# A change to a kernel

A Trainium2 kernel in raw Bass. Each change is traced through the code before it is run; then its result is given, and at the end why.

## The inputs

From the reference program:

~~~python
D_MODEL = 1024
BATCH = 1
SEQ = 256
DEPTH = 2
HEAD_DIM = 64
N_HEADS_A = D_MODEL // (2 * HEAD_DIM)
N_HEADS_B = D_MODEL // (2 * HEAD_DIM)
N_HEADS_C = D_MODEL // (2 * HEAD_DIM)
A_WIDTH = N_HEADS_A * HEAD_DIM
B_WIDTH = N_HEADS_B * HEAD_DIM
HYB_IN = 3 * A_WIDTH + 3 * B_WIDTH + N_HEADS_B
DIFF_QK = 2 * N_HEADS_C * HEAD_DIM
DIFF_V = N_HEADS_C * 2 * HEAD_DIM
D_FF = 2816
CONV_WIDTH = 3
ROPE_THETA = 10000.0
DILATED_PATTERNS = ((128, 1), (512, 4), (2048, 16))
BLOCK_Q = 128
NORM_EPS = 1e-6
SUBLN_EPS = 1e-5
N_EVEN = (DEPTH + 1) // 2
N_ODD = DEPTH // 2
CHUNK = 64
Q_BLOCK = 128
EPS = 1e-6
A_HEADS = 8
A_NOPE = 64
A_ROPE = 32
A_VDIM = 64
A_QLORA = 256
A_KVLORA = 128
B_HEADS = 4
B_DIM = 64
POOL_WINDOWS = (2, 4, 8, 16)
POOL_CH = 64
A_WIDTH_2 = A_HEADS * A_VDIM
B_WIDTH_2 = B_HEADS * B_DIM
C_WIDTH = len(POOL_WINDOWS) * POOL_CH
D_MIX = A_WIDTH_2 + B_WIDTH_2 + C_WIDTH
A_IN = A_QLORA + A_KVLORA + A_ROPE
B_IN = 3 * B_WIDTH_2
D_IN = A_IN + B_IN + C_WIDTH
def setup_inputs(seed=0):
    out = dict(first_inputs(seed))
    for name, value in second_inputs(seed + 1).items():
        if name != "x":
            out[name + "_2"] = value
    return out
def setup_inputs(seed=0):
    import zlib
    import numpy as np
    out = dict(_drawn_inputs(seed))
    spreads = {}
    factors = {'q_norm_g_2': 5.3,
     'kv_norm_g_2': 3.049,
     'final_g_2': 21.821,
     'pool_scale_2': 2.824,
     'b_group_2': 15.222}
    for name, (base, spread) in spreads.items():
        noise = np.random.default_rng([zlib.crc32(name.encode()), seed]).standard_normal(out[name].shape)
        drawn = base * np.exp(spread * noise) if base else spread * noise
        out[name] = __import__('jax').numpy.asarray(drawn.astype(out[name].dtype))
    for name, factor in factors.items():
        out[name] = (out[name] * factor).astype(out[name].dtype)
    return out
~~~

## The kernel

This version passes the check below. Parts that the changes do not touch are left out, as marked.

~~~python
import math
import numpy as np
import concourse.bass as bass
from concourse import mybir
from contextlib import ExitStack
F32 = mybir.dt.float32
F32R = mybir.dt.float32r
ALU = mybir.AluOpType
ACT = mybir.ActivationFunctionType
AX = mybir.AxisListType
P = 128
S = 256
NT = S // P
D = 1024
KT = D // P
HD = 64
# ... lines 17 to 24 left out
CH = 2048
RING = 3
# ... lines 27 to 32 left out
MLA_SCALE = float(MLA_QK) ** -0.5
G0W, G1W, G2W = 416, 512, 512
C_FB = 0
C_HYB = 1
C_HYB_OUT = C_HYB + 12
C_FFN = [C_HYB_OUT + 4, 0]
C_DIFF = C_FFN[0] + 3 * NFB
C_DIFF_OUT = C_DIFF + 12
# ... lines 41 to 51 left out
CAP = 64
# ... lines 53 to 85 left out
SMALL, SMALL_N = _columns([
    ("attn_g", 2 * KT), ("ffn_g", 2 * KT), ("norm1_g", 2 * KT), ("norm2_g", 2 * KT), ("c_g", 2 * 3),
    ("subln", 1), ("conv_b", 2 * FT), ("conv_w", 2 * 3 * FT), ("b_f", 1), ("router_b", 2),
    ("pool_scale", 2 * 256), ("lam", 4 * HD), ("pool_w", 2 * 4 * HD)])
CONST, CONST_N = _columns([
    ("ident", P), ("ones", P), ("minus_half", 16), ("upper", P), ("dilated", 384), ("causal", 384), ("chunked", 384),
    ("strict", 384), ("cos_q", NT * HD), ("sin_q", NT * HD), ("cos_k", NT * HD), ("sin_k", NT * HD),
    ("cos_m", NT * 32), ("sin_m", NT * 32), ("pool", 4 * 384), ("iota", 8), ("iota64", 8),
    ("inv_c", 4),
    ("before", P), ("slot", P), ("chunk_of", 24)])
MLA_BANKS = (2, 0)
# ... lines 97 to 103 stand in the diff
    return 2 * (k // 4) + k % 2, k % 4 // 2
T_L0, T_L0O, T_F0, T_L1, T_L1O, T_F1 = range(6)
def t_layer(l, j):
    return 6 + 4 * l + j
def build(nc, x, stream, router, small, const, fgain, out):
    es = ExitStack()
    with es:
        def sb(name, shape, dt=F32):
            return es.enter_context(nc.sbuf_tensor(name, shape, dt))
        def sem(name):
            return es.enter_context(nc.semaphore(name))
        ring_at = -(-nc.sbuf_base // 32) * 32
        raw = sb("raw", [P, RING, CH])
        wh = sb("w_high", [P, RING, CH], F32R)
        wl = sb("w_low", [P, RING, CH], F32R)
        h = sb("residual", [P, NT, D])
        tok_at = -(-nc.sbuf_base // 32) * 32
        tok = sb("tok", [P, NT, D])
        xh_at = -(-nc.sbuf_base // 32) * 32
        xh = sb("x_high", [P, KT, S], F32R)
        xl = sb("x_low", [P, KT, S], F32R)
# ... lines 125 to 144 left out
        rden = sb("rden", [P, 16, NT])
# ... lines 146 to 169 left out
        gain_sub = sb("gain_sub", [P, 1])
# ... lines 171 to 176 left out
        forget_mask = [zm[:, i, :] for i in range(4)] + [a[:, i * 384:(i + 1) * 384] for a in (rope_flat, stick_flat) for i in range(2)]
# ... lines 178 to 209 left out
        router_wh, router_wl = (sb(f"router_{n}", [P, KT * (NG + NE)], F32R) for n in ("high", "low"))
# ... lines 211 to 213 left out
        B = [es.enter_context(nc.psum_tensor(f"bank{i}", [P, 512], F32)) for i in range(8)]
        x_in = [sem(f"x_in{t}") for t in range(NT)]
        head_in, const_in, small_in, fg_in, out_done = map(sem, (
            "const_head_in", "const_in", "small_in", "fg_in", "out_done"))
        half_in = [[sem(f"chunk_in{i}_{part}") for part in range(2)] for i in range(RING)]
        w_high, w_low, chunk_used = map(sem, ("w_high_ready", "w_low_ready", "chunk_used"))
        ssq_ready, rstd_ready, tok_ready = map(sem, ("ssq_ready", "rstd_ready", "tok_ready"))
        pool_step = sem("pool_step")
        t_done, t_high, t_low = map(sem, ("t_done", "t_high_ready", "t_low_ready"))
        h_ready, bank_done = sem("h_ready"), sem("bank_done")
        dve_step, act_step = sem("dve_step"), sem("act_step")
        qk_tok_ready, qk_tr, qkT_ready, v_ready = map(sem, ("qk_tok_ready", "qk_transposed", "qkT_ready", "v_ready"))
        rows_done, fmask_ready = sem("forget_rows_done"), sem("forget_mask_ready")
        f_z, f_neg, f_ln, negc_ready = map(sem, ("forget_z_ready", "forget_neg_ready", "forget_ln_ready", "neg_c_ready"))
        s_done, nm_ready, p_ready, p_tr, pT_ready, pv_done, o_done = map(sem, (
            "scores_done", "neg_max_ready", "probs_ready", "probs_transposed", "probsT_ready", "pv_done", "o_done"))
        hss_ready, hrs_ready, lam_sum, lam_exp = map(sem, ("head_ssq_ready", "head_rstd_ready", "lam_sum", "lam_exp"))
        conv_init, conv_ready, silu_ready, hid_ready, g_high, g_low = map(sem, (
            "conv_init", "conv_ready", "silu_ready", "hid_ready", "hid_high_ready", "hid_low_ready"))
# ... lines 233 to 238 stand in the diff
            "lanes_ready", "places_done", "pick_ready", "turner_ready", "spread_done", "spread_ready", "combine_ready",
            "route_ready"))
        tok_high_ready, tok_low_ready, gx_done, x_even, x_odd = map(sem, (
            "tok_high_ready", "tok_low_ready", "slots_gathered", "slots_even_ready", "slots_odd_ready"))
        ys_half_done, ys_high_ready, ys_ready, sc_done = map(sem, (
            "result_half_done", "result_high_ready", "result_ready", "scatter_done"))
        over_turn = [sem(f"overflow_turn{l}") for l in range(LAYERS)]
        over_in = [sem(f"overflow_chunk_in{l}") for l in range(LAYERS)]
        c_ssq_ready, c_rstd_ready, c_tok_ready, mla_group, mla_q_copied = map(sem, (
            "c_ssq_ready", "c_rstd_ready", "c_tok_ready", "mla_group_done", "mla_q_copied"))
        z_done, na_ready, nexp_ready, ln_ready, sp_ready, cum_done, d_ready, a_ready, spv_done = map(sem, (
            "stick_z_done", "stick_na_ready", "stick_exp_ready", "stick_ln_ready", "stick_sp_ready", "stick_cum_done",
            "stick_d_ready", "stick_a_ready", "stick_pv_done"))
        pool_d, pool_dT, pool_y = map(sem, ("pool_d_done", "pool_dT_ready", "pool_y_done"))
        router_in, router_high, router_low = map(sem, ("router_in", "router_high_ready", "router_low_ready"))
        r_products = sem("router_products_done")
        r_biased, r_done, r_sub, r_exp, r_dif, r_exp2 = map(sem, (
            "router_biased", "router_done", "router_sub_ready", "router_exp_ready", "router_dif_ready", "router_exp2_ready"))
        block = es.enter_context(nc.Block())
        def cs(name, a=0, b=None):
            lo, hi = CONST[name]
            return con[:, lo + a:hi if b is None else lo + b]
# ... lines 261 to 263 left out
        ident = cs("ident")
        @block.sync
        def _(sync):
# ... lines 267 to 273 left out
            for c in range(1, RING):
                for part in range(2):
                    cols = slice(part * CH // 2, (part + 1) * CH // 2)
# ... lines 277 to 279 left out
            def load(c):
# ... lines 281 to 284 left out
                for part in range(2):
                    cols = slice(part * n, part * n + n)
# ... lines 287 to 331 left out
        def _(pool):
# ... lines 333 to 351 left out
            for j in range(8):
                pool.wait_ge(hss_ready, j + 1)
                cols = slice(2 * j, 2 * j + 2)
# ... lines 355 to 376 left out
        def _(act):
# ... lines 378 to 383 left out
            def split(c, off=0):
                u = c % RING
                if S_LAYER[1] <= c < S_LAYER[1] + RING:
                    act.wait_ge(part_used, last_part(RING + u) + 1)
                if c >= RING or not isinstance(off, int):
                    act.wait_ge(chunk_used, off * RING + (c - RING + 1))
                n = WIDTH.get(c, CH) // 2
                for half in range(2):
                    cols = slice(half * n, half * n + n)
                    act.wait_ge(half_in[u][half], (off + c // RING) * 16 + 16)
                    nc.scalar.activation(wh[:, u, cols], raw[:, u, cols], ACT.Copy).then_inc(w_high, 1)
            def rms(additions, by_half=False):
                for i, (t, half) in enumerate(HALVES[by_half]):
                    if additions:
                        act.wait_ge(h_ready, 4 * (additions - 1) + i + 1)
                    elif half == 0:
                        act.wait_ge(x_in[t], 16)
                    cols = slice(half * 512, half * 512 + 512)
                    nc.scalar.activation(tok[:, t, cols], h[:, t, cols], ACT.Square, scale=float(D) ** -0.5,
                                         accum_out=ssq[:, t, half:half + 1]).then_inc(ssq_ready, 1)
            def high(q, dst, gain, free):
                act.wait_ge(chunk_used, free) if free else None
                for k in range(T_TILES[q]):
                    b, at = t_place(k)
                    act.wait_ge(t_done, T_BANK_BASE[q] + b + 1)
# ... lines 409 to 414 stand in the diff
                for t in range(NT):
                    act.wait_ge(qk_tr, 2 * n + t + 1)
                    nc.scalar.activation(dst[0:rows, tile:tile + 4, t * P:(t + 1) * P],
                                         B[6 + t][0:rows, :].rearrange("p (a s) -> p a s", a=4), ACT.Copy)\
                        .then_inc(qkT_ready, 1)
            def copy_v(c, banks, at, src=None):
                act.wait_ge(chunk_used, c + 1)
                for t in range(NT):
                    nc.scalar.activation(v[:, t, at:at + 512], B[banks + t][:, :], ACT.Copy).then_inc(v_ready, 1)
            def softmaxes(first, heads, between=None):
                for a in heads:
                    act.wait_ge(nm_ready, first + a + 1)
                    if a >= 2:
                        act.wait_ge(p_tr, first + a - 1)
                    for t, lo, hi in ((0, 0, 128), (1, 128, 384)):
                        ins = nc.scalar.activation(pr[:, a % 2, lo:hi], sm[:, a % 2, lo:hi], ACT.Exp,
                                                   bias=nmax[:, a, t:t + 1], scale=-1.0,
                                                   accum_out=den[:, a, t:t + 1])
                    ins.then_inc(p_ready, 1)
                    if between is not None:
                        between(a)
            def head_squares(a):
                if a % 2 and a >= 3:
                    j = (a - 3) // 2
                    act.wait_ge(o_done, 16 + 2 * j + 2)
                    for t in range(NT):
                        ins = nc.scalar.activation((rope_a, rope_b)[j // 4][:, t, (j % 4) * P:(j % 4 + 1) * P],
                                                   tok[:, t, j * P:(j + 1) * P], ACT.Square,
                                                   accum_out=hss[:, 2 * j + t:2 * j + t + 1])
                    ins.then_inc(hss_ready, 1)
# ... lines 445 to 456 left out
            def plain(c0, n):
                for c in range(c0, c0 + n):
                    split(c + AHEAD)
            def glu(l):
                c0 = C_FFN[l]
                nc_b, nc_w = SMALL["conv_b"][0] + l * FT, SMALL["conv_w"][0] + l * 3 * FT
                def tile(f, fi, u, c, off, lookahead):
# ... lines 464 to 468 left out
                    nc.scalar.activation(conv[:, u, :], B[4 + u][:, 0:S], ACT.Identity, bias=bcol,
                                         scale=wcol).then_inc(conv_init, 1)
# ... lines 471 to 497 left out
            def moe(l):
# ... lines 499 to 537 left out
                with act.If(overflow):
                    turn_is = over_turn[l]
                    act.wait_ge(turn_is, 2)
                    for k in range(KT):
                        ins = nc.scalar.activation(xg[0][:, k, :], B[k // 2][:, (k % 2) * S:(k % 2 + 1) * S], ACT.Copy,
                                                   scale=ps("norm2_g", l * KT + k, l * KT + k + 1))
# ... lines 544 to 556 left out
            split(C_FB)
            act.wait_ge(small_in, 16)
            high(T_L0, xh, lambda k: ps("attn_g", k, k + 1), 0)
            split(1)
            split(AHEAD)
            act.wait_ge(chunk_used, C_FB + 1)
            nc.scalar.activation(f_w[0], B[2][0:8, 0:S], ACT.Identity,
                                 bias=sml[0:8, SMALL["b_f"][0]:SMALL["b_f"][1]]).then_inc(f_z, 1)
            act.wait_ge(f_neg, 1)
# ... lines 566 to 574 stand in the diff
            glu(0)
            rms(2)
            high(T_L1, xh, lambda k: ps("attn_g", KT + k, KT + k + 1), C_DIFF)
# ... lines 578 to 587 stand in the diff
            glu(1)
            rms(4)
            for l in range(LAYERS):
                c0 = S_LAYER[l]
                rms(5 + 2 * l)
                high(t_layer(l, 0), xh, lambda k: ps("norm1_g", l * KT + k, l * KT + k + 1), c0)
                plain(c0, 2)
                act.wait_ge(chunk_used, c0 + 2)
                for t in range(NT):
                    for j, (a, b) in enumerate(((0, 256), (256, 384))):
# ... lines 598 to 606 left out
                def stick(function, first, n, ready, done, x, **kw):
                    for i in range(first, first + n):
                        act.wait_ge(ready, 4 * l + i + 1)
                        nc.scalar.activation(x[:, i, :], x[:, i, :], function, **kw).then_inc(done, 1)
                def mla_plain(i, at, with_v):
                    first = MLA_BANKS[i % 2]
                    act.wait_ge(*((mla_group, 2 * l + i // 2 + 1) if i % 2 == 0 else (chunk_used, c0 + C_UQ + i // 2 + 1)))
                    act.wait_ge(qk_tr, 2 * (n + at) + 2)
                    for t in range(NT):
                        src = B[first + t][:, 0:512 if with_v else 384].rearrange("p (a d) -> p a d", a=4)
                        if with_v:
                            nc.scalar.activation(v[:, t, 256 * (i % 2):256 * (i % 2) + 256].rearrange("p (a d) -> p a d", a=4),
                                                 src[:, :, HD:2 * HD], ACT.Copy).then_inc(v_ready, 1)
                        nc.scalar.activation(mla_tok[i % 2][:, t, :].rearrange("p (a d) -> p a d", a=4)[:, :, 0:HD],
                                             src[:, :, 0:HD], ACT.Copy).then_inc(mla_q_copied, 1)
# ... lines 622 to 652 left out
                for t in range(NT):
                    nc.scalar.activation(tok_high[:, t, :], tok[:, t, :], ACT.Copy).then_inc(tok_high_ready, 1)
# ... lines 655 to 659 left out
        def _(dve):
            step = [0]
            tt, ts, stt = nc.vector.tensor_tensor, nc.vector.tensor_scalar, nc.vector.scalar_tensor_tensor
            def link(ins):
                step[0] += 1
                ins.then_inc(dve_step, 1)
                dve.wait_ge(dve_step, step[0])
            def split(c, off=0):
                u = c % RING
                if S_LAYER[1] <= c < S_LAYER[1] + RING:
                    dve.wait_ge(part_used, last_part(2 * RING + u) + 1)
                n = WIDTH.get(c, CH) // 2
                for half in range(2):
                    cols = slice(half * n, half * n + n)
                    dve.wait_ge(w_high, off * (2 * RING) + (2 * c + half + 1))
                    tt(wl[:, u, cols], raw[:, u, cols], wh[:, u, cols].bitcast(F32), ALU.subtract).then_inc(w_low, 1)
            def plain(c0, n):
                for c in range(c0, c0 + n):
                    split(c + AHEAD)
            def normed(n):
                dve.wait_ge(rstd_ready, 2 * n + 1)
                ts(tok[:, 0, :], h[:, 0, :], rstd[:, 0:1], None, ALU.mult).then_inc(tok_ready, 1)
                dve.wait_ge(rstd_ready, 2 * n + 2)
                for half in range(2):
                    cols = slice(half * 512, half * 512 + 512)
                    ts(tok[:, 1, cols], h[:, 1, cols], rstd[:, 1:2], None, ALU.mult).then_inc(tok_ready, 1)
            def low(q, dst, hi, gain):
                for k in range(T_TILES[q]):
                    b, at = t_place(k)
# ... lines 689 to 694 stand in the diff
                dve.wait_ge(chunk_used, c + 1)
                for t in range(NT):
                    src = B[banks + t][:, :].rearrange("p (a d) -> p a d", a=8)
                    co = cs(cos, t * HD, (t + 1) * HD).unsqueeze(1).broadcast_to([P, 8, HD])
                    si = cs(sin, t * HD, (t + 1) * HD).unsqueeze(1).broadcast_to([P, 8, HD])
# ... lines 700 to 706 left out
                    tt(qk_tok[:, t, :], rope_a[:, t, :], rope_b[:, t, :], ALU.add).then_inc(qk_tok_ready, 1)
            def scaled(n, c, banks, parts):
                dve.wait_ge(chunk_used, c + 1)
# ... lines 710 to 714 left out
            def attention(first, n, masks, scale, dv, diff, between=None, score_bank=0, turned_bank=6):
# ... lines 716 to 724 left out
                def probs(a):
                    dve.wait_ge(p_tr, first + a + 1)
                    step[0] += 1
                    nc.vector.reciprocal(rden[:, a, :], den[:, a, :]).then_inc(dve_step, 1)
                    if a >= 2:
                        dve.wait_ge(pv_done, first + a - 1)
                    nc.vector.tensor_copy(prT[:, a % 2, :], B[turned_bank + a % 2][:, 0:384]).then_inc(pT_ready, 1)
                    if diff and a % 2:
                        dve.wait_ge(dve_step, step[0])
# ... lines 734 to 749 stand in the diff
                    ins.then_inc(o_done, 1)
                scale_step = {}
                def start():
                    scores(0)
                    scores(1)
                def rest():
                    probs(0)
                    for a in range(n):
# ... lines 758 to 761 left out
                        outputs(a)
                        if between is not None:
                            between(a)
                    dve.wait_ge(o_done, first + n)
                return start, rest
            def head_norms(a):
                if a % 2 and a >= 3:
                    j = (a - 3) // 2
                    dve.wait_ge(hrs_ready, j + 1)
# ... lines 771 to 787 stand in the diff
                for half in range(2):
                    add_bank(0, half, None)
                    add_bank(1, half, c0 + 2 * half + 1)
                    if half == 0 and more:
                        split(c0 + 2 + AHEAD)
            def glu(l):
                c0 = C_FFN[l]
                cw = SMALL["conv_w"][0] + l * 3 * FT
                def tile(f, fi, u, buf):
# ... lines 797 to 807 left out
                    tt(gl[:, buf, u, :], hid[:, u, :], gh[:, buf, u, :].bitcast(F32), ALU.subtract).then_inc(g_low, 1)
# ... lines 809 to 825 left out
            def route(l):
                A3 = lambda j, n: rw[:, j, 0:NT * n].rearrange("p (t e) -> p t e", t=NT)
                col = lambda j: rw[:, j, 0:NT]
# ... lines 829 to 896 left out
            def moe(l):
                p0, q0 = l * NPAIR, l * NQUAD
                def slots_odd(g, j, bank):
                    dve.wait_ge(gx_done, 4 * (l * NG + g) + j + 1)
                    gain = ps("norm2_g", l * KT + 2 * j, l * KT + 2 * j + 2).unsqueeze(2).broadcast_to([P, 2, 4 * CAP])
# ... lines 902 to 911 left out
                def add():
                    for half in range(2):
                        dve.wait_ge(sc_done, 2 * (q0 + NQUAD) - 1 + half)
                        for t in range(NT):
                            cols = slice(half * 512, half * 512 + 512)
# ... lines 917 to 929 left out
                for p in range(NPAIR):
# ... lines 931 to 938 left out
                    for half in range(2 * (p % 2)):
                        dve.wait_ge(ys_high_ready, 2 * (q0 + q) + half + 1)
                        cols = slice(half * 512, (half + 1) * 512)
# ... lines 942 to 947 left out
                with dve.If(overflow):
# ... lines 949 to 956 left out
                    for half in range(2):
                        for t in range(NT):
                            cols = slice(half * 512, half * 512 + 512)
# ... lines 960 to 982 left out
            ts(gain_sub[:, :], ps("subln"), 1.0 - LAM_INIT, None, ALU.mult).then_inc(lam_sum, 1)
            dve.wait_ge(const_in, 16)
            dve.wait_ge(f_z, 1)
            stt(f_w[1], f_w[0], -1.0, f_w[0], ALU.mult, ALU.min).then_inc(f_neg, 1)
# ... lines 987 to 993 left out
            def forget_masks(first):
                for i in range(first, first + 4):
# ... lines 996 to 999 left out
                    tt(forget_mask[i][:, P:384], rows, cs("causal", P, 384), ALU.add).then_inc(fmask_ready, 1)
            def projections(c0, qk_first, kinds, start, between=None):
                for g in range(6):
# ... lines 1003 to 1006 left out
                    split(c + 1 + AHEAD)
                    if between is not None and g in (2, 3):
                        between(4 * (g - 2))
                    if g < 4:
                        kinds(g, qk_first + g, c + 1, 2 * (g % 2))
            def kinds0(g, n, c, banks):
                if g < 2:
                    rope(n, c, banks, *(("cos_q", "sin_q"), ("cos_k", "sin_k"))[g])
                else:
# ... lines 1016 to 1028 stand in the diff
            glu(0)
            normed(2)
            low(T_L1, xl, xh, lambda k: ps("attn_g", KT + k, KT + k + 1))
# ... lines 1032 to 1043 stand in the diff
            glu(1)
            gained(4, 1)
            for l in range(LAYERS):
                c0 = S_LAYER[l]
                n = 8 + 5 * l
                if l:
                    split(c0)
# ... lines 1051 to 1056 left out
                for t in range(NT):
# ... lines 1058 to 1063 left out
                    tt(kr_tok[:, t, :], rope_a[:, t, 0:32], rope_b[:, t, 0:32], ALU.add).then_inc(c_tok_ready, 1)
                scaled(n, c0 + 3, 2, [(0, 256, HD ** -0.5), (256, 512, 1.0)])
                low(t_layer(l, 1), cl, ch, lambda k: ps("c_g", l * 3 + k, l * 3 + k + 1))
                def stick_masked(first):
                    for i in range(first, first + 2):
                        dve.wait_ge(z_done, 4 * l + i + 1)
                        link(tt(zm[:, i, :], B[4 + i % 2][:, 0:384], cs("strict"), ALU.add))
                        stt(sw[:, i, :], zm[:, i, :], -1.0, zm[:, i, :], ALU.mult, ALU.min).then_inc(na_ready, 1)
# ... lines 1072 to 1108 left out
                def other_outputs(a):
                    if a == 6:
                        dve.wait_ge(pool_y, l + 1)
                        scale = ps("pool_scale", l * 256, l * 256 + 256).unsqueeze(1).broadcast_to([P, NT, 256])
# ... lines 1113 to 1115 left out
                start, rest = attention(32 + 8 * l, 8, lambda a: cs("chunked"), MLA_SCALE, HD, False, other_outputs, 2, 0)
# ... lines 1117 to 1130 left out
        def _(pe):
            mm = nc.tensor.matmul
            def product(o, ah, al, bh, bl, start, stop, **kw):
                mm(o, ah, bh, start=start, stop=False, **kw)
                mm(o, ah, bl, start=False, stop=False, **kw)
                return mm(o, al, bh, start=False, stop=stop, **kw)
            def low_half(c, half, off=0):
                pe.wait_ge(w_low, off * (2 * RING) + (2 * c + half + 1))
            def group(c0, n, banks, width, q=None, done=None):
                kt = KT // n
                for j in range(n):
                    u = (c0 + j) % RING
                    for t in range(NT):
                        for kk in range(kt):
                            k = j * kt + kk
                            if t == 0 and kk % (kt // 2) == 0:
                                low_half(c0 + j, kk // (kt // 2))
                            if q is not None and t == 0:
                                pe.wait_ge(t_low, T_BASE[q] + k + 1)
                            ins = product(banks[t], xh[:, k, t * P:(t + 1) * P], xl[:, k, t * P:(t + 1) * P],
                                          wh[:, u, kk * width:(kk + 1) * width], wl[:, u, kk * width:(kk + 1) * width],
                                          k == 0, k == KT - 1)
                        if done is not None and j == n - 1 and t < NT - 1:
                            ins.then_inc(done, 1)
                    ins.then_inc(chunk_used, 1)
                    yield j
# ... lines 1157 to 1163 left out
            def run(steps):
                for _ in steps:
                    pass
# ... lines 1167 to 1180 left out
            def transposes(q, src, need, nk=KT, sem=None):
                pe.wait_ge(tok_ready if sem is None else sem, need)
                for b in range(T_BANKS[q]):
                    for k in (k for k in range(nk) if t_place(k)[0] == b):
                        for t in range(NT):
                            at = t_place(k)[1] * S + t * P
                            ins = nc.tensor.transpose(B[4 + b][:, at:at + P], src[:, t, k * P:(k + 1) * P], ident)
                    ins.then_inc(t_done, 1)
# ... lines 1189 to 1209 left out
            def projections(c0, n0, q, start, between=None):
                for g in range(6):
# ... lines 1212 to 1218 left out
                    for j in group(c0 + 2 * g, 2, [B[b][:, :], B[b + 1][:, :]], 512, q if g == 0 else None):
                        if j == 0 and 1 <= g <= 4:
                            qk_transposes(n0 + g - 1)
                        if j == 0 and g in (2, 3) and between is not None:
                            between(4 * (g - 2))
                        if j == 0 and g == 5:
# ... lines 1225 to 1231 stand in the diff
                    o = B[score_bank + a % 2]
                    q, k = operands(a)
                    for lo, hi, t in ((0, 128, 0), (128, 384, 1)):
                        ins = mm(o[:, lo:hi], q[:, t * P:(t + 1) * P], k[:, 0:hi - lo], start=True, stop=True)
                    ins.then_inc(s_done, 1)
                def turn(a):
                    pe.wait_ge(p_ready, first + a + 1)
                    if a >= 2:
                        pe.wait_ge(pT_ready, first + a - 1)
                    for j in range(3):
                        ins = nc.tensor.transpose(B[turned_bank + a % 2][:, j * P:(j + 1) * P], pr[:, a % 2, j * P:(j + 1) * P], ident)
# ... lines 1243 to 1255 stand in the diff
                def rest():
                    turn(0)
                    for a in range(n):
                        if a + 2 < n:
                            scores(a + 2)
                        if between is not None:
# ... lines 1262 to 1269 stand in the diff
                              bank_done))
            def down(c, off, buf, last, first=False):
                u = c % RING
                for t in range(NT):
                    for half in range(2):
                        for k in range(2):
                            if t == 0 and half == 0:
                                low_half(c, k, off)
# ... lines 1278 to 1281 left out
                        if last and not (t and half):
                            ins.then_inc(bank_done, 1)
                ins.then_inc(chunk_used, 1)
            def glu(l):
                c0 = C_FFN[l]
                f0 = l * FT
                def up(fi, u, c, off, q=None):
# ... lines 1289 to 1291 left out
                    for g in range(2):
                        for k in range(KT):
# ... lines 1294 to 1296 left out
                            if q is not None and g == 0:
                                pe.wait_ge(t_low, T_BASE[q] + max(k, 2) + 1)
                            ins = product(B[4 + u][:, g * S:(g + 1) * S], wh[:, s, lo:lo + P], wl[:, s, lo:lo + P],
                                          xh[:, k, :], xl[:, k, :], k == 0, k == KT - 1)
                    ins.then_inc(chunk_used, 1)
# ... lines 1302 to 1316 left out
            def moe(l):
# ... lines 1318 to 1393 left out
                def scatter(q, half):
                    pe.wait_ge(ys_ready, 2 * (q0 + q) + half + 1)
                    cols = slice(half * 512, (half + 1) * 512)
# ... lines 1397 to 1475 left out
            def tokens_ready():
                toks[0] += 2
                return toks[0]
            normed_transposes(T_L0)
            low_half(C_FB, 1)
            narrow(wh[:, C_FB, :], wl[:, C_FB, :], 8, B[2], T_L0).then_inc(chunk_used, 1)
# ... lines 1482 to 1503 stand in the diff
                c0 = S_LAYER[l]
                n = 8 + 5 * l
                vr = 8 + 6 * l
                normed_transposes(t_layer(l, 0))
                run(group(c0, 2, [B[0][:, 0:G0W], B[1][:, 0:G0W]], G0W, t_layer(l, 0)))
                run(group(c0 + 2, 2, [B[2][:, :], B[3][:, :]], G1W))
                pe.wait_ge(c_tok_ready, 2 * l + 2)
                for j in group(c0 + 4, 2, [B[0][:, :], B[1][:, :]], G2W):
# ... lines 1512 to 1515 left out
                def stick_scores(first):
                    for i in range(first, first + 2):
# ... lines 1518 to 1523 left out
                        mm(b[:, S:384], k[:, P:S], q[:, P:S], start=True, stop=True).then_inc(z_done, 1)
# ... lines 1525 to 1568 left out
                def other_mixers(a):
                    if a == 0:
                        pe.wait_ge(qkT_ready, 2 * (n + 5))
                        for g in range(4):
                            o = B[6 + g // 2][0:HD, (g % 2) * S:(g % 2 + 1) * S]
                            col = 768 + g * HD
# ... lines 1575 to 1579 left out
                    if a == 3:
# ... lines 1581 to 1588 left out
                        for i in range(4):
                            pe.wait_ge(a_ready, 4 * l + i + 1)
                            lo, col = i * HD, 512 + i * HD
                            z0, z1 = (B[7][:, t * S + lo:t * S + lo + HD] for t in range(NT))
# ... lines 1593 to 1600 left out
                start, rest = attention(32 + 8 * l, 8, latent_heads, lambda a, t: v[:, t, a * HD:(a + 1) * HD], HD,
# ... lines 1602 to 1625 left out
def _constants():
# ... lines 1627 to 1639 left out
    count = sum(((lag >= 0) & (lag % d == 0) & (lag <= w)).astype(np.int64) for w, d in ((128, 1), (512, 4), (2048, 16)))
# ... lines 1641 to 1706 left out
        c0 = C_LAYER[l]
# ... lines 1708 to 1760 left out
~~~

## The check

Each version is built for the chip and then run in the instruction-level simulator with its race detector on. The run must end, and the outputs must be finite and agree with the reference within bounds. A version can fail by a data race, a semaphore race, a deadlock, NaN or inf, wrong values, a read of memory that it has not written, or a refusal by the build. The simulator fills memory that was never written with NaN and refuses most reads of bytes that still belong to an earlier tile. The race detector takes semaphore waits and drains, with what follows from them, as order. Queue order serves between TensorE's matmuls and transposes, except in the row-tile case below; on another engine it does not order a compute instruction's write after an earlier compute instruction's read, whatever the distance. It also counts as data races, when nothing orders them, two engines on one PSUM bank and 32-partition quadrant, reads included; two matmuls from different row tiles of one tiling mode into one bank and quadrant; and two Pool instructions in which different Q7 cores both read or both write the same 16 partitions, the cores being counted from each operand's start partition. A wait on an engine's compute instruction covers its earlier compute instructions. Most reads of SBUF or PSUM bytes last written under another tensor's name are refused, padding included.

## Change 1, to the kernel above

~~~diff
--- before.py
+++ after.py
@@ -97,7 +97,7 @@
 CONST_HEAD = CONST["minus_half"][1]
 T_TILES = [8, 8, 8, 8, 8, 8] + [8, 3, 8, 8] * LAYERS
 T_BASE = [sum(T_TILES[:q]) for q in range(len(T_TILES) + 1)]
-T_BANKS = [2 * (n // 3) for n in T_TILES]
+T_BANKS = [KT if q in (1, 4) else 2 * (n // 3) for q, n in enumerate(T_TILES)]
 T_BANK_BASE = [sum(T_BANKS[:q]) for q in range(len(T_BANKS) + 1)]
 HALVES = {False: [(0, 0), (0, 1), (1, 0), (1, 1)], True: [(0, 0), (1, 0), (0, 1), (1, 1)]}
 def t_place(k):
@@ -233,6 +233,7 @@
         m_silu, m_hid, m_tr, m_turned = map(sem, (
             "expert_silu_ready", "expert_hid_ready", "expert_hid_transposed", "expert_hid_turned"))
         zero_ready = sem("zero_ready")
+        head_normed = sem("heads_normed")
         slot_in = [[sem(f"expert_part_in{i}_{half}") for half in range(2)] for i in range(SLOTS)]
         part_used = sem("expert_part_used")
         lanes_ready, place_done, pick_ready, turner_ready, spread_done, spread_ready, comb_ready, route_ready = map(sem, (
@@ -409,6 +410,11 @@
                     if at:
                         act.wait_ge(t_low, T_BASE[q] + k - 1)
                     nc.scalar.activation(dst[:, k, :], B[4 + b][:, at * S:at * S + S], ACT.Copy, scale=gain(k)).then_inc(t_high, 1)
+            def tile_high(q, j, gain, free):
+                if j == 0:
+                    act.wait_ge(chunk_used, free)
+                act.wait_ge(t_done, T_BANK_BASE[q] + j + 1)
+                nc.scalar.activation(xh[:, j, :], B[4 + j % 2][:, S:2 * S], ACT.Copy, scale=gain).then_inc(t_high, 1)
             def one(k):
                 return cs("ones", 0, 1)
             def qkT_copy(n, dst, tile, rows=P):
@@ -566,9 +572,15 @@
             link(nc.scalar.activation(f_w[2], f_w[1], ACT.Exp))
             nc.scalar.activation(f_w[3], f_w[2], ACT.Ln, bias=1.0).then_inc(f_ln, 1)
             projections(C_HYB, 0, 0)
-            softmaxes(0, range(2, 16))
-            high(T_L0O, xh, one, C_HYB_OUT)
-            plain(C_HYB_OUT, 3)
+            def beside_l0(a):
+                if a % 2 == 0 and a >= 4:
+                    tile_high(T_L0O, (a - 4) // 2, one(0), C_HYB_OUT)
+                if a in (8, 12):
+                    split(C_HYB_OUT + a // 4)
+            softmaxes(0, range(2, 16), beside_l0)
+            tile_high(T_L0O, 6, one(0), C_HYB_OUT)
+            tile_high(T_L0O, 7, one(0), C_HYB_OUT)
+            split(C_HYB_OUT + 4)
             rms(1, True)
             high(T_F0, xh, lambda k: ps("ffn_g", k, k + 1), C_FFN[0])
             split(C_FFN[0] - 1 + AHEAD)
@@ -578,10 +590,18 @@
             act.wait_ge(lam_sum, 1)
             nc.scalar.activation(lamb[:, 2:4], lamb[:, 0:2], ACT.Exp).then_inc(lam_exp, 1)
             projections(C_DIFF, 4, 16)
-            softmaxes(16, range(2, 16), head_squares)
+            def beside_l1(a):
+                head_squares(a)
+                if a % 2 == 0 and a >= 6:
+                    tile_high(T_L1O, (a - 6) // 2, gain_sub[:, 0:1], C_DIFF_OUT)
+                if a in (8, 14):
+                    split(C_DIFF_OUT + 2 + a // 14)
+            softmaxes(16, range(2, 16), beside_l1)
+            tile_high(T_L1O, 5, gain_sub[:, 0:1], C_DIFF_OUT)
             head_squares(17)
-            high(T_L1O, xh, lambda k: gain_sub[:, 0:1], C_DIFF_OUT)
-            plain(C_DIFF_OUT, 3)
+            tile_high(T_L1O, 6, gain_sub[:, 0:1], C_DIFF_OUT)
+            tile_high(T_L1O, 7, gain_sub[:, 0:1], C_DIFF_OUT)
+            split(C_DIFF_OUT + 4)
             rms(3, True)
             high(T_F1, xh, lambda k: ps("ffn_g", KT + k, KT + k + 1), C_FFN[1])
             split(C_FFN[1] - 1 + AHEAD)
@@ -689,6 +709,10 @@
                     dve.wait_ge(t_high, T_BASE[q] + k + 1)
                     stt(dst[:, k, :], B[4 + b][:, at * S:at * S + S], gain(k), hi[:, k, :].bitcast(F32),
                         ALU.mult, ALU.subtract).then_inc(t_low, 1)
+            def tile_low(q, j, gain):
+                dve.wait_ge(t_high, T_BASE[q] + j + 1)
+                stt(xl[:, j, :], B[4 + j % 2][:, S:2 * S], gain, xh[:, j, :].bitcast(F32), ALU.mult, ALU.subtract)\
+                    .then_inc(t_low, 1)
             def one(k):
                 return cs("ones", 0, 1)
             def rope(n, c, banks, cos, sin):
@@ -734,16 +758,27 @@
                         step[0] += 1
                         ts(rden[:, a, :], rden[:, a, :], lamb[:, 6:7], None, ALU.mult).then_inc(dve_step, 1)
                     scale_step[a] = step[0]
-                def outputs(a):
+                def pair_outputs(a):
                     dve.wait_ge(dve_step, scale_step[a])
                     dve.wait_ge(pv_done, first + a + 1)
-                    if diff and a % 2:
+                    z = B[4 + a // 2 % 2][:, 0:4 * HD].rearrange("p (t j d) -> p t j d", t=NT, j=2)
+                    r = rden[:, a - 1:a + 1, :].rearrange("p j t -> p t j").unsqueeze(3).broadcast_to([P, NT, 2, HD])
+                    o = tok[:, :, (a - 1) * HD:(a + 1) * HD].rearrange("p t (j d) -> p t j d", j=2)
+                    tt(o, z, r, ALU.mult).then_inc(o_done, 2)
+                def outputs(a):
+                    if not diff:
+                        if a % 2:
+                            pair_outputs(a)
+                        return
+                    dve.wait_ge(dve_step, scale_step[a])
+                    dve.wait_ge(pv_done, first + a + 1)
+                    if a % 2:
                         dve.wait_ge(o_done, first + a)
                     for t in range(NT):
                         z = B[4 + a % 2][:, t * dv:(t + 1) * dv]
-                        col = (a // 2 if diff else a) * dv
+                        col = a // 2 * dv
                         o = tok[:, t, col:col + dv]
-                        if diff and a % 2:
+                        if a % 2:
                             ins = stt(o, z, rden[:, a, t:t + 1], o, ALU.mult, ALU.add)
                         else:
                             ins = ts(o, z, rden[:, a, t:t + 1], None, ALU.mult)
@@ -771,17 +806,22 @@
                     for t in range(NT):
                         o = tok[:, t, j * P:(j + 1) * P]
                         ins = ts(o, o, hrs[:, 2 * j + t:2 * j + t + 1], None, ALU.mult)
-                    if j == 7:
-                        ins.then_inc(tok_ready, 2)
+                    ins.then_inc(head_normed, 1)
             banks_read = [0]
-            def add_bank(t, half, c):
+            def add_bank(t, half, c, first=0):
                 if c is None:
                     banks_read[0] += 1
                     dve.wait_ge(bank_done, banks_read[0])
                 else:
                     dve.wait_ge(chunk_used, c + 1)
                 cols = slice(half * 512, half * 512 + 512)
-                tt(h[:, t, cols], h[:, t, cols], B[2 * half + t][:, :], ALU.add).then_inc(h_ready, 1)
+                tt(h[:, t, cols], h[:, t, cols], B[2 * (half ^ first) + t][:, :], ALU.add).then_inc(h_ready, 1)
+            def out_sums(c0):
+                for half in range(2):
+                    add_bank(0, half, None, 1)
+                    add_bank(1, half, c0 + 2 * half + 1, 1)
+                    if half == 0:
+                        split(c0 + 4)
             def out_projection(c0, more=True):
                 split(c0 + AHEAD)
                 split(c0 + 1 + AHEAD)
@@ -1016,13 +1056,17 @@
                     scaled(n, c, banks, [(0, 512, HD ** -0.5 if g == 2 else 1.0)])
             def kinds1(g, n, c, banks):
                 rope(n, c, banks, *(("cos_q", "sin_q"), ("cos_k", "sin_k"))[g % 2])
-            start, rest = attention(0, 16, lambda a: cs("dilated") if a < 8 else forget_mask[a - 8], 1.0, HD, False)
+            def beside_l0(a):
+                if a % 2 == 0 and a >= 2:
+                    tile_low(T_L0O, (a - 2) // 2, one(0))
+                if a in (8, 12):
+                    split(C_HYB_OUT + a // 4)
+            start, rest = attention(0, 16, lambda a: cs("dilated") if a < 8 else forget_mask[a - 8], 1.0, HD, False, beside_l0)
             projections(C_HYB, 0, kinds0, start, forget_masks)
             dve.wait_ge(fmask_ready, 8)
             rest()
-            nc.vector.engine_nop().then_inc(tok_ready, 2)
-            low(T_L0O, xl, xh, one)
-            out_projection(C_HYB_OUT)
+            tile_low(T_L0O, 7, one(0))
+            out_sums(C_HYB_OUT)
             normed(1)
             low(T_F0, xl, xh, lambda k: ps("ffn_g", k, k + 1))
             split(C_FFN[0] - 1 + AHEAD)
@@ -1032,12 +1076,19 @@
             dve.wait_ge(lam_exp, 1)
             link(tt(lamb[:, 5:6], lamb[:, 3:4], lamb[:, 2:3], ALU.subtract))
             link(ts(lamb[:, 6:7], lamb[:, 5:6], -LAM_INIT, None, ALU.add))
-            start, rest = attention(16, 16, lambda a: cs("causal"), 1.0, P, True, head_norms)
+            def beside_l1(a):
+                head_norms(a)
+                if a % 2 == 0 and a >= 4:
+                    tile_low(T_L1O, (a - 4) // 2, gain_sub[:, 0:1])
+                if a in (8, 14):
+                    split(C_DIFF_OUT + 2 + a // 14)
+            start, rest = attention(16, 16, lambda a: cs("causal"), 1.0, P, True, beside_l1)
             projections(C_DIFF, 4, kinds1, start)
             rest()
             head_norms(17)
-            low(T_L1O, xl, xh, lambda k: gain_sub[:, 0:1])
-            out_projection(C_DIFF_OUT)
+            tile_low(T_L1O, 6, gain_sub[:, 0:1])
+            tile_low(T_L1O, 7, gain_sub[:, 0:1])
+            out_sums(C_DIFF_OUT)
             normed(3)
             low(T_F1, xl, xh, lambda k: ps("ffn_g", KT + k, KT + k + 1))
             split(C_FFN[1] - 1 + AHEAD)
@@ -1225,7 +1276,7 @@
                             pe.wait_ge(qkT_ready, 2 * (n0 + 4))
                             pe.wait_ge(v_ready, n0 + 2)
                             start()
-            def attention(first, n, operands, v_of, dv, between=None, score_bank=0, turned_bank=6):
+            def attention(first, n, operands, v_of, dv, between=None, score_bank=0, turned_bank=6, later=None):
                 def scores(a):
                     if a >= 2:
                         pe.wait_ge(nm_ready, first + a - 1)
@@ -1243,13 +1294,18 @@
                     ins.then_inc(p_tr, 1)
                 def values(a):
                     pe.wait_ge(pT_ready, first + a + 1)
-                    if a >= 2:
-                        pe.wait_ge(o_done, first + a - 1)
-                    z = B[4 + a % 2]
+                    if dv == P:
+                        if a >= 2:
+                            pe.wait_ge(o_done, first + a - 1)
+                        z0, z1 = (B[4 + a % 2][:, t * P:(t + 1) * P] for t in range(NT))
+                    else:
+                        if a >= 4 and a % 2 == 0:
+                            pe.wait_ge(o_done, first + a - 2)
+                        z0, z1 = (B[4 + a // 2 % 2][:, t * P + a % 2 * HD:t * P + (a % 2 + 1) * HD] for t in range(NT))
                     pt = prT[:, a % 2, :]
-                    mm(z[:, 0:dv], pt[:, 0:P], v_of(a, 0), start=True, stop=True)
-                    mm(z[:, dv:2 * dv], pt[:, P:2 * P], v_of(a, 0), start=True, stop=False)
-                    mm(z[:, dv:2 * dv], pt[:, 2 * P:3 * P], v_of(a, 1), start=False, stop=True).then_inc(pv_done, 1)
+                    mm(z0, pt[:, 0:P], v_of(a, 0), start=True, stop=True)
+                    mm(z1, pt[:, P:2 * P], v_of(a, 0), start=True, stop=False)
+                    mm(z1, pt[:, 2 * P:3 * P], v_of(a, 1), start=False, stop=True).then_inc(pv_done, 1)
                 def start():
                     scores(0)
                     scores(1)
@@ -1262,8 +1318,32 @@
                             between(a)
                         if a + 1 < n:
                             turn(a + 1)
+                        if later is not None:
+                            later(a)
                         values(a)
                 return start, rest
+            def tile_turn(q, j, done, count):
+                pe.wait_ge(done, count)
+                if j >= 2:
+                    pe.wait_ge(t_low, T_BASE[q] + j - 1)
+                for t in range(NT):
+                    ins = nc.tensor.transpose(B[4 + j % 2][:, S + t * P:S + (t + 1) * P], tok[:, t, j * P:(j + 1) * P], ident)
+                ins.then_inc(t_done, 1)
+            def tile_out(q, c0, j, t):
+                c = c0 + j // 4
+                if t == 0:
+                    pe.wait_ge(t_low, T_BASE[q] + j + 1)
+                    if j % 2 == 0:
+                        low_half(c, j % 4 // 2)
+                cols = slice(j % 4 * 512, j % 4 * 512 + 512)
+                ins = product(B[2 + t][:, :], xh[:, j, t * P:(t + 1) * P], xl[:, j, t * P:(t + 1) * P],
+                              wh[:, c % RING, cols], wl[:, c % RING, cols], j == 0, j == KT - 1)
+                if t and j % 4 == 3:
+                    ins.then_inc(chunk_used, 1)
+                if t == 0 and j == KT - 1:
+                    ins.then_inc(bank_done, 1)
+            def other_half(c0):
+                run(group(c0 + 2, 2, [B[0][:, :], B[1][:, :]], 512, None, bank_done))
             def out_projection(c0, q):
                 for half in range(2):
                     run(group(c0 + 2 * half, 2, [B[2 * half][:, :], B[2 * half + 1][:, :]], 512, None if half else q,
@@ -1482,22 +1562,46 @@
             def head_rows(a):
                 r = (a % 2) * HD
                 return qT[r:r + HD, a // 2, :], kT[r:r + HD, a // 2, :]
-            start, rest = attention(0, 16, head_rows, lambda a, t: v[:, t, a * HD:(a + 1) * HD], HD)
+            def beside_l0(a):
+                if a % 2 == 0 and a >= 2:
+                    tile_turn(T_L0O, (a - 2) // 2, o_done, a)
+                if a % 2 and a >= 3:
+                    tile_out(T_L0O, C_HYB_OUT, (a - 3) // 2, 0)
+            def later_l0(a):
+                if a % 2 and a >= 3:
+                    tile_out(T_L0O, C_HYB_OUT, (a - 3) // 2, 1)
+            start, rest = attention(0, 16, head_rows, lambda a, t: v[:, t, a * HD:(a + 1) * HD], HD, beside_l0, later=later_l0)
             projections(C_HYB, 0, None, start, forget_rows)
             pe.wait_ge(v_ready, 4)
             rest()
             pe.wait_ge(const_in, 16)
-            transposes(T_L0O, tok, tokens_ready())
-            out_projection(C_HYB_OUT, T_L0O)
+            tile_turn(T_L0O, 7, o_done, 16)
+            for t in range(NT):
+                tile_out(T_L0O, C_HYB_OUT, 7, t)
+            other_half(C_HYB_OUT)
             normed_transposes(T_F0)
             glu(0)
             normed_transposes(T_L1)
-            start, rest = attention(16, 16, head_rows, lambda a, t: v[:, t, (a // 2) * P:(a // 2 + 1) * P], P)
+            def beside_l1(a):
+                if a % 2 == 0 and a >= 4:
+                    tile_turn(T_L1O, (a - 4) // 2, head_normed, (a - 2) // 2)
+                if a % 2 and a >= 5:
+                    tile_out(T_L1O, C_DIFF_OUT, (a - 5) // 2, 0)
+            def later_l1(a):
+                if a % 2 and a >= 5:
+                    tile_out(T_L1O, C_DIFF_OUT, (a - 5) // 2, 1)
+            start, rest = attention(16, 16, head_rows, lambda a, t: v[:, t, (a // 2) * P:(a // 2 + 1) * P], P, beside_l1,
+                                    later=later_l1)
             projections(C_DIFF, 4, T_L1, start)
             pe.wait_ge(v_ready, 8)
             rest()
-            transposes(T_L1O, tok, tokens_ready())
-            out_projection(C_DIFF_OUT, T_L1O)
+            tile_turn(T_L1O, 6, head_normed, 7)
+            for t in range(NT):
+                tile_out(T_L1O, C_DIFF_OUT, 6, t)
+            tile_turn(T_L1O, 7, head_normed, 8)
+            for t in range(NT):
+                tile_out(T_L1O, C_DIFF_OUT, 7, t)
+            other_half(C_DIFF_OUT)
             normed_transposes(T_F1)
             glu(1)
             for l in range(LAYERS):
~~~

### Trace

1. Hunks in order.
- `T_BANKS`: entries 1 and 4 go from 4 to 8 and shift `T_BANK_BASE`.
- New semaphore `head_normed`.
- ACT: `tile_high` reads `B[4 + j % 2][:, S:2 * S]` and writes `xh`. `softmaxes` gets `beside_l0` and `beside_l1`, with chunk splits moved inside.
- DVE: `tile_low` reads the same PSUM half and writes `xl`. `pair_outputs` serves non-diff heads (`o_done` +2). `head_norms` now increments `head_normed` per pair. `add_bank` gains `first`, and `out_sums` is new.
- DVE top level: the `engine_nop` on `tok_ready` is removed, and `beside_l0`/`beside_l1` are added.
- PE: `later` hook, a new `values` placement in B4/B5, `tile_turn` (B4/B5 columns 256:512), `tile_out` (B2/B3), `other_half` (B0/B1). Two `tokens_ready()` calls are removed.

2. Counts. `tile_turn` increments `t_done` once per j, eight in all, which matches `KT`. `tok_ready` loses +2 twice, and `toks` loses two calls of `toks[0] += 2`, so the two sides agree. `o_done` still totals 16 per attention. `bank_done` rises once in `tile_out` at j = 7, t = 0 and once through `other_half`; `out_sums` waits twice. `add_bank` with `first=1` takes half 0 from B2/B3 and half 1 from B0/B1, as PE fills them.

3. Chunks, layer 0. `C_HYB_OUT` is 13. The old `plain(C_HYB_OUT, 3)` followed by `split(C_FFN[0] - 1 + AHEAD)` is consistent with AHEAD = 2, so splits 15, 16, 17 are needed. The new calls give 13+2, 13+3, 13+4. Split 16 at ACT a = 12 waits `chunk_used` 14, which comes from `tile_out` j = 3, t = 1 in PE `later(9)`. Nothing is circular there. For the diff layer `2 + a // 14` gives +2 and +3, then +4; chunk +0 is used at PE a = 11, before ACT a = 14 needs it.

4. Is `pair_outputs` legal? z is one PSUM input viewed as t, j, d with steps 128, 64, 1, matching columns `t * P + a % 2 * HD`. r is SBUF with steps 1, 2, 0: three free dims, within the three-dimensional patterns the Trainium skill names for this form. Its rden columns a-1 and a are covered by the wait on `scale_step[a]`.

5. Do the `start=True` flags harm an open group? The Trainium skill's PSUM page says the first matmul clears bits over the bank and quadrants. z1's start and its accumulating matmul are adjacent on PE, so no other start in B4/B5 falls between them. The values stay intact.

6. Banks 4 and 5 in layer 0. Take e = 2j + 2. PE iteration e issues `tile_turn` j into B[4 + j%2] after `o_done` e, so pair j has been read. `values(e)` and `values(e+1)` belong to pair j+1 and go to the other bank. PE iteration e+1 runs `tile_out` j, waiting `t_low` j+1, before `values(e+2)` returns to bank j%2. For j = 0: turn in B4 at a = 2, values 2 and 3 in B5, low 0 awaited at a = 3, `values(4)` in B4. For the last, j = 7: `o_done` 16, B5, after every value. ACT's read comes after `t_done`, and DVE's after `t_high`. Each bank has one user at a time, so layer 0 is ordered.

7. Could layer 0 hang? PE at e+1 needs `tile_low` j (DVE between(e)), which needs `tile_high` j (ACT after softmax e+2). That softmax needs neg-max e+2, whose scores PE issues at the start of iteration e, and `p_tr` e+1, from iteration e-1. The DVE lines before `outputs(a)` are left out, but the score and probability work there needs only PE work of iteration e. The chain ends.

8. xh: `tile_high` at j = 0 waits `chunk_used` 13, after the last projection read. xl follows through `t_high`. B2/B3 were last read for v; PE waits `v_ready` 4 before `rest()`, and 8 in the diff layer.

9. Banks 4 and 5 in layer 1 differ, because dv is P: `z0, z1 = (B[4 + a % 2][:, t * P:(t + 1) * P] ...)`. Heads alternate banks, rather than pairs. `tile_turn` j runs at PE a = e = 2j + 4 into B[4 + j%2] columns 256:512. Question: does `values(e)` in the same iteration meet it? Take j = 0, e = 4. PE issues `scores(6)`, `tile_turn(T_L1O, 0, ...)` into B4, `turn(5)`, then `values(4)` into B4 columns 0:256. Its waits are `pT_ready` for head 4 and `o_done` `first + 3`; neither concerns `t_high` or `t_low`. The first PE wait on `t_low` for tile 0 is in `tile_out` at a = 5.

10. The other side: ACT runs `tile_high(T_L1O, 0, ...)` at a = 6, reading B4 columns 256:512. What orders it against `values(4)`? ACT holds `t_done` (before `turn(5)`), `p_tr` `first + 5` (`turn(4)`, iteration 3) and `nm_ready` for head 6. Head 6's scores come from the start of PE iteration 4. Even if DVE placed `probs(5)` before that maximum, its waits reach `p_tr` of `turn(5)` and `pv_done` of `values(3)`. `head_squares(5)` waits `o_done` 20, heads 0 to 3. None covers `values(4)`, and `values(4)` waits on nothing that follows `tile_high(0)`. A PE write and an ACT read of one bank, all quadrants, are left unordered. Disjoint columns do not help: the Trainium skill's PSUM page counts bank and quadrant, not address.

11. A second pair meets there. DVE `outputs(4)` reads B4 columns 0:256 after `pv_done` and before `tile_low` 0. ACT's `tile_high(0)` reads B4 with no wait on that `o_done`, so two readers on one bank are also unordered. The same recurs for j = 2, 4, 6. For odd j, e.g. j = 1 at e = 6, the tile is in B5 while `values(6)` is in B4, and `values(7)` follows the `t_low` wait in `tile_out` 1; those are ordered.

12. The later layers use the pair placement through `pair_outputs`. B4 and B5 are first written no sooner than before, and `values(4)` waits `o_done` for the first pair. The mixer lines between are left out; nothing printed there conflicts.

13. Weighing: counts, chunks, layer 0 and operand rules hold. The diff layer is forecast to be flagged at tile 0, where `tile_high` on ACT shares bank 4 with `values(4)` on PE and `outputs(4)` on DVE without order. It follows from the printed waits on every schedule, and no earlier fault was found.

Verdict before the run: it fails with a data race (chance of passing: 7 in 100).

### Result

The version failed with a data race.

~~~text
PsumBankConflict: PSUM bank conflict (core 0): Activation READ(bank4) and the earlier PE WRITE(bank4) both use PSUM bank 4, partitions 0-31, and nothing orders them: the earlier instruction is PE instruction #2329 and engine Activation is only synchronized with PE instructions through #2323.
Prior Instruction I-7560 :  PE Matmult out=[dt.float32@bank4_set+128:[[512, 128], [1, 128]]] in=[dt.float32@v_set+1280:[[2048, 128], [1, 128]], dt.float32@probs_set+1024:[[1536, 128], [1, 128]]] start_tensor_calc=False stop_tensor_calc=True tile_size=(128, 128) tile_position=(0, 0)  update:S[pv_done]++1
Current Instruction I-2025 : ACT Activation wait:S[t_done]>=21 out=[dt.float32r@x_high_set:[[2048, 128], [1, 256]]] in=[dt.float32@bank4_set+256:[[512, 128], [1, 256]], 0, dt.float32@gain_sub_set:[[1, 128], [1, 1]], 0] func=ActivationFunctionType.Copy  update:S[t_high_ready]++1
~~~

## Trying a fix

Steps 10 and 11 found this. `t_done>=21` is `T_BANK_BASE[4]` = 20 plus 1, tile 0 of `T_L1O`. PE #2329, I-7560, writes bank4 from column 128 out of `v_set`: the accumulating product of `values(4)`. Activation I-2025, synchronized only through #2323, reads columns 256:512. Tiles 2, 4 and 6 choose bank 4 likewise.

~~~diff
--- before.py
+++ after.py
@@ -106,4 +106,6 @@
 def t_layer(l, j):
     return 6 + 4 * l + j
+def tile_bank(q, j):
+    return 5 if q == T_L1O else 4 + j % 2
 def build(nc, x, stream, router, small, const, fgain, out):
     es = ExitStack()
@@ -415,5 +417,5 @@
                     act.wait_ge(chunk_used, free)
                 act.wait_ge(t_done, T_BANK_BASE[q] + j + 1)
-                nc.scalar.activation(xh[:, j, :], B[4 + j % 2][:, S:2 * S], ACT.Copy, scale=gain).then_inc(t_high, 1)
+                nc.scalar.activation(xh[:, j, :], B[tile_bank(q, j)][:, S:2 * S], ACT.Copy, scale=gain).then_inc(t_high, 1)
             def one(k):
                 return cs("ones", 0, 1)
@@ -712,5 +714,5 @@
             def tile_low(q, j, gain):
                 dve.wait_ge(t_high, T_BASE[q] + j + 1)
-                stt(xl[:, j, :], B[4 + j % 2][:, S:2 * S], gain, xh[:, j, :].bitcast(F32), ALU.mult, ALU.subtract)\
+                stt(xl[:, j, :], B[tile_bank(q, j)][:, S:2 * S], gain, xh[:, j, :].bitcast(F32), ALU.mult, ALU.subtract)\
                     .then_inc(t_low, 1)
             def one(k):
@@ -1328,5 +1330,5 @@
                     pe.wait_ge(t_low, T_BASE[q] + j - 1)
                 for t in range(NT):
-                    ins = nc.tensor.transpose(B[4 + j % 2][:, S + t * P:S + (t + 1) * P], tok[:, t, j * P:(j + 1) * P], ident)
+                    ins = nc.tensor.transpose(B[tile_bank(q, j)][:, S + t * P:S + (t + 1) * P], tok[:, t, j * P:(j + 1) * P], ident)
                 ins.then_inc(t_done, 1)
             def tile_out(q, c0, j, t):
~~~

Tile j of the diff layer now stays in B5 while `values(2j + 4)` and its output use B4. `head_normed` j + 1 follows `outputs(2j + 3)`, the last B5 read, and `tile_out` awaits tile j's `t_low` before `values(2j + 5)` or the next turn. Reusing one bank needs no new wait and changes no count. The remaining risk is a second fault in the later layers' pair outputs, where mixer lines are left out. Chance of passing: 84 in 100.

The patched version passed the check.

The run confirms that diff-layer tiles in B5 pass the simulator; the patched version was not run on a chip. It cures the fault, with no wait or count changed, and gives up only the tiles' alternation between banks in that layer. One detail needs care. In the forecast, `outputs(2j + 3)` fits tiles 0 to 6; tile 7 follows `outputs(15)`.

## Why change 1 failed

The deciding rule, in the check's text and the Trainium skill's PSUM page, is one bank and quadrant, whatever the columns. Before the change, `transposes(T_L1O, tok, tokens_ready())` stood after `rest()`, behind the `tok_ready` that `head_norms` gave for the last pair, so all heads' outputs had been read. A chip is at risk too: the PSUM page says overlapping access raises `PSUM_COLLISION` with wrong reads.

The trace in hindsight. Steps 9 and 10 decided it, naming exactly the pair in the message.

Step 11 is false in "The same recurs for j = 2, 4, 6": tile 6 is turned after `rest()`, behind `head_normed` 7, which `head_norms(15)` gives after `outputs(15)`. Only j = 2 and 4 repeat it inside the loop.

Step 11's second pair, `outputs(4)` against ACT's read, was not reported. The patched version does not have it, since tile 0 is now in B5 while `outputs(4)` reads B4. What step 11 says of odd j, that the `t_low` wait in `tile_out` comes before the next head in B5, now serves every tile turned inside the loop.

Step 2's "`o_done` still totals 16 per attention" holds only for the two 16-head calls: `attention(32 + 8 * l, 8, ...)` gives 8, so the slip hides no fault.

Steps 7, 10 and 12 leaned on left-out lines; for step 10 the message settles that nothing there covered `values(4)`. The patched version keeps the interleaving of both layers and `pair_outputs`, and its pass bears out steps 4 to 8 and the forecast of step 12 for the simulator.

To carry over. When transposes are moved into a loop and share a PSUM bank with that loop's matmuls in other columns, check per bank and quadrant that accesses of different engines are ordered, one way or the other: the tile's transposes and its readers against the loop's matmuls and the readers of their results. A bank rotation that works with heads stored in pairs need not work with one head per bank.
